# A change to a kernel

A Trainium2 kernel in raw Bass. Each change is traced through the code before it is run; then its result is given, and at the end why.

## The inputs

From the reference program:

~~~python
D_MODEL = 1024
BATCH = 1
SEQ = 512
DEPTH = 1
DEC_BATCH = 8
DEC_SEQ = 16
PAST_LEN = 256
CHUNK = 64
N_META = 16
META_CHUNK = -1
Q_BLOCK = 128
D_CONV = D_MODEL
CONV_W = 3
N_HEADS = 8
D_QK = 64
D_V = 2 * D_QK
D_ATTN = N_HEADS * D_V
PROJ_SIZES = (D_CONV, D_CONV, D_CONV, N_HEADS * 2 * D_QK, N_HEADS * 2 * D_QK, D_ATTN, D_MODEL, D_MODEL)
PROJ_SPLITS = (D_CONV, 2 * D_CONV, 3 * D_CONV, 3 * D_CONV + N_HEADS * 2 * D_QK, 3 * D_CONV + N_HEADS * 4 * D_QK, 3 * D_CONV + N_HEADS * 4 * D_QK + D_ATTN, 3 * D_CONV + N_HEADS * 4 * D_QK + D_ATTN + D_MODEL)
D_PROJ = 3 * D_CONV + N_HEADS * 4 * D_QK + D_ATTN + 2 * D_MODEL
N_GROUPS = 4
EXP_PER_GROUP = 8
N_EXPERTS = N_GROUPS * EXP_PER_GROUP
TOP_K_INNER = 2
D_EXPERT = D_MODEL // 4
ALPHA = (2.0 * DEPTH) ** 0.25
BETA = (8.0 * DEPTH) ** -0.25
LN_EPS = 1e-5
RMS_EPS = 1e-5
kernel_name = 'hybrid_conv_diffattn_hmoe_stream_step'
_drawn_inputs = setup_inputs
def setup_inputs(seed: int = 0) -> dict:
    key = jax.random.key(seed)
    ks = jax.random.split(key, 24)
    nrm = jax.random.normal
    f32 = jnp.float32
    return {
        'x_prompt': nrm(ks[0], (BATCH, SEQ, D_MODEL), f32),
        'x_sample': nrm(ks[1], (DEC_BATCH, DEC_SEQ, D_MODEL), f32),
        'cache_k': nrm(ks[2], (DEPTH, DEC_BATCH, N_META + PAST_LEN, N_HEADS, 2 * D_QK), f32),
        'cache_v': nrm(ks[3], (DEPTH, DEC_BATCH, N_META + PAST_LEN, N_HEADS, D_V), f32),
        'state_conv': nrm(ks[4], (DEPTH, DEC_BATCH, CONV_W - 1, D_CONV), f32),
        'meta_tokens': nrm(ks[5], (N_META, D_MODEL), f32),
        'w_in': nrm(ks[6], (DEPTH, D_MODEL, D_PROJ), f32) * D_MODEL ** -0.5,
        'conv_w': nrm(ks[7], (DEPTH, CONV_W, D_CONV), f32) * CONV_W ** -0.5,
        'lambda_qk': nrm(ks[8], (DEPTH, 4, D_QK), f32) * 0.1,
        'subln_g': 1.0 + 0.02 * nrm(ks[9], (DEPTH, D_V), f32),
        'w_branch': nrm(ks[10], (DEPTH, 2, D_CONV, D_MODEL), f32) * D_CONV ** -0.5,
        'w_out': nrm(ks[11], (DEPTH, D_MODEL, D_MODEL), f32) * (D_MODEL ** -0.5 * BETA),
        'ln1_g': 1.0 + 0.02 * nrm(ks[12], (DEPTH, D_MODEL), f32),
        'ln1_b': 0.02 * nrm(ks[13], (DEPTH, D_MODEL), f32),
        'w_group': nrm(ks[14], (DEPTH, D_MODEL, N_GROUPS), f32) * D_MODEL ** -0.5,
        'b_group': 0.01 * nrm(ks[15], (DEPTH, N_GROUPS), f32),
        'w_router': nrm(ks[16], (DEPTH, D_MODEL, N_EXPERTS), f32) * D_MODEL ** -0.5,
        'b_router': 0.01 * nrm(ks[17], (DEPTH, N_EXPERTS), f32),
        'w_gate_up': nrm(ks[18], (DEPTH, N_EXPERTS, D_MODEL, 2 * D_EXPERT), f32) * D_MODEL ** -0.5,
        'w_down': nrm(ks[19], (DEPTH, N_EXPERTS, D_EXPERT, D_MODEL), f32) * (D_EXPERT ** -0.5 * BETA),
        'ln2_g': 1.0 + 0.02 * nrm(ks[20], (DEPTH, D_MODEL), f32),
        'ln2_b': 0.02 * nrm(ks[21], (DEPTH, D_MODEL), f32),
    }
def setup_inputs(seed=0):
    import zlib
    import numpy as np
    out = dict(_drawn_inputs(seed))
    spreads = {}
    factors = {'subln_g': 6.148, 'b_group': 174.034, 'b_router': 8.0, 'ln2_g': 25.573, 'ln2_b': 23.831}
    for name, (base, spread) in spreads.items():
        noise = np.random.default_rng([zlib.crc32(name.encode()), seed]).standard_normal(out[name].shape)
        drawn = base * np.exp(spread * noise) if base else spread * noise
        out[name] = jnp.asarray(drawn.astype(out[name].dtype))
    for name, factor in factors.items():
        out[name] = (out[name] * factor).astype(out[name].dtype)
    return out
~~~

## The kernel

This version passes the check below. Parts that the changes do not touch are left out, as marked.

~~~python
from contextlib import ExitStack
import concourse.bass as bass
import numpy as np
from concourse import mybir
F32 = mybir.dt.float32
F32R = mybir.dt.float32r
U32 = mybir.dt.uint32
I32 = mybir.dt.int32
ALU = mybir.AluOpType
ACT = mybir.ActivationFunctionType
AX = mybir.AxisListType
P = 128
D = 1024
KT = D // P
META, SEQ, STREAMS, NEW, PAST = 16, 512, 8, 16, 256
SAMPLE = STREAMS * NEW
T = META + SEQ + SAMPLE
TOK = SEQ + SAMPLE
HALF = T // 2
TB = TOK // P
# ... lines 21 to 25 left out
LAM_INIT = 0.2
ALPHA = 2.0 ** 0.25
EPS = 1e-5
# ... lines 29 to 34 stand in the diff
ROUND = 1.5 * 2 ** 23
NONE = 1 << 15
COL = {"h": 0, "bg": D, "cg": 2 * D, "q": 3 * D, "k": 4 * D, "v": 5 * D, "gc": 6 * D, "ga": 7 * D}
UNITS = ["h", "cg", "bg", "gc", "ga", "k", "v", "q"]
NU = len(UNITS)
C_ID, C_SPREAD, C_MASK, C_UPPER = 0, 128, 384, 640
C_GROUP, C_EXPERT, C_BLOCK, C_FIRST, C_SIGN, C_TOKEN, C_COLUMN = 768, 800, 832, 848, 880, 881, 892
C_END = C_COLUMN + P
def constants():
# ... lines 44 to 46 left out
    for g in range(2):
        for r in range(P):
            s, q = 4 * g + r // 32, r % 16
            c[r, C_SPREAD + P * g + 16 * s + q] = 1.0
            c[r, C_MASK + P * g:C_MASK + P * (g + 1)] = np.where(row // 16 == s, 0.0, MASKED)
# ... lines 52 to 61 left out
def wait(eng, sem, value):
    if not isinstance(value, int) or value > 0:
        eng.wait_ge(sem, value)
def slab(nc, ctx, name, floats):
    base = (nc.sbuf_base + 31) // 32 * 32
    ctx.enter_context(nc.sbuf_tensor(name, [P, floats], F32))
    return lambda name, shape, dt, at: nc.alloc_sbuf_tensor_at(name, shape, dt, offset=base + 4 * at)
def project_and_attend(nc, d, keep):
    with ExitStack() as ctx:
        sb = lambda name, shape, dt=F32: ctx.enter_context(nc.sbuf_tensor(name, shape, dt))
        pb = lambda name, shape: ctx.enter_context(nc.psum_tensor(name, shape, F32))
        sem = lambda name: ctx.enter_context(nc.semaphore(name))
# ... lines 74 to 76 left out
        w_hi, w_lo = sb("w_hi", [P, 2, KT, P], F32R), sb("w_lo", [P, 2, KT, P], F32R)
# ... lines 78 to 101 left out
        x_rows = [buf[:, 8 * n:8 * n + 8, :].rearrange("p a b -> p (a b)") for buf in (k_cache, v_cache) for n in range(2)]
# ... lines 103 to 107 left out
        square, root, ones, eps, gain = sb("square", [P, TOK]), sb("root", [P, TOK]), sb("ones", [P, P]), sb("eps", [P, 1]), sb("gain", [P, 2])
# ... lines 109 to 114 left out
        ident = const[:, C_ID:C_ID + P]
# ... lines 116 to 121 left out
        s = {n: sem("a_" + n) for n in names}
        x_in = [sem(f"a_x_in{b}") for b in range(TB)]
        w_in_sem = [sem("a_w_in0"), sem("a_w_in1")]
        gate_stored = [sem("a_gate_stored0"), sem("a_gate_stored1")]
        gate_in = [sem("a_gate_in0"), sem("a_gate_in1")]
        evicted = [sem("a_evicted0"), sem("a_evicted1")]
# ... lines 128 to 217 left out
        def _(pe):
# ... lines 219 to 303 left out
            def turn_cache(i, f):
                if f % 2 == 0:
                    bank, full, free, n = bank_t, "t_full", "t_free", fill_t(i, f // 2)
                else:
                    bank, full, free, n = bank_o, "o_full", "o_free", fill_o(i, f // 2) + 1
# ... lines 309 to 437 left out
        def _(act):
# ... lines 439 to 510 left out
            def take_turned(i, b):
                act.wait_ge(s["t_full"], fill_t(i, T_PROMPT + b) + 1)
                act.copy(mixT[:, 0:b + 1, P * b:P * (b + 1)], bank_t[:, 0:P * (b + 1)].rearrange("p (t q) -> p t q", q=P))
                cols = slice(P * b, P * (b + 1))
                act.copy(mixT_meta[0:32, cols], meta_T[b]).then_inc(s["t_free"], 1)
# ... lines 516 to 519 left out
            def take_rows(i, n):
                if n == 0:
                    wait(act, s["kv_stored"], 96 * i)
                rows = (k_rows, v_rows)[n]
# ... lines 524 to 633 left out
        def _(v):
# ... lines 635 to 637 left out
                v.tensor_tensor(w_lo[:, u % 2], w_raw[:, u % 2], w_hi[:, u % 2].bitcast(F32), ALU.subtract).then_inc(s["split_lo"], 1)
# ... lines 639 to 674 left out
            def evict_cg(i):
# ... lines 676 to 687 left out
                for t in (2, 1, 0):
                    tap = taps[:, bass.ds(i, 1), t:t + 1].rearrange("p a b -> p (a b)")
                    to = conv[:, SEQ:TOK].rearrange("p (s q) -> p s q", q=NEW)
# ... lines 691 to 749 left out
            def take_turned(i, b):
                v.wait_ge(s["t_free"], fill_t(i, T_PROMPT + b) + 1)
                cols = slice(P * b, P * (b + 1))
                v.tensor_tensor(mixT_meta[32:64, cols], meta_T[b], mixT_meta[0:32, cols].bitcast(F32),
                                ALU.subtract).then_inc(s["mix_meta_lo"], 1)
                v.tensor_copy(mixT_meta[64:96, cols], mixT_meta[0:32, cols].bitcast(F32)).then_inc(s["mix_meta_copied"], 1)
# ... lines 756 to 765 left out
            def norm(i):
# ... lines 767 to 770 left out
                v.scalar_tensor_tensor(y, y, gain[:, 1:2], root[:], ALU.mult, ALU.mult).then_inc(s["normed"], 1)
            def split_conv():
                for k in range(KT):
                    v.wait_ge(s["yc_hi_done"], k + 1)
                    v.tensor_tensor(x_lo[:, k, 0:TOK], yc[:, k], x_hi[:, k, 0:TOK].bitcast(F32), ALU.subtract).then_inc(s["yc_lo_done"], 1)
            def split_head(k):
                v.wait_ge(s["ya_hi_done"], k + 1)
                v.tensor_tensor(ya_lo[:, k], ya[:, k], ya_hi[:, k].bitcast(F32), ALU.subtract).then_inc(s["ya_lo_done"], 1)
            def evict_branch(br, m, par):
                n = BRANCH[br] + m
                v.wait_ge(s["gate_ready"], KT * br + m + 1)
                for half in range(2):
                    cols = slice(TOK // 2 * half, TOK // 2 * (half + 1))
                    v.wait_ge(s["half_done"], 2 * n + half + 1)
                    to = one(yc, m, cols) if br == 0 else gated[:, cols]
                    v.tensor_tensor(to, bank_u[half][:, 0:TOK // 2], gate[:, par, cols], ALU.mult).then_inc(evicted[half], 1)
            def norm_and_evict(i):
# ... lines 788 to 797 left out
                v.scalar_tensor_tensor(y, y, gain[:, 1:2], root[:], ALU.mult, ALU.mult).then_inc(s["normed"], 1)
# ... lines 799 to 853 left out
            def second_branch(q, par, end):
# ... lines 855 to 859 left out
                if end:
                    v.wait_ge(s["gate_ready"], 2 * KT)
                    for half in range(2):
# ... lines 863 to 866 left out
                        v.tensor_tensor(one(yc, m, cols), gated[:, cols], one(yc, m, cols), ALU.add).then_inc(s["merged_done"], 1)
                        v.wait_ge(s["merged_hi"], m + half + 1)
                        v.tensor_tensor(one(x_lo, m, cols), one(yc, m, cols), one(x_hi, m, cols).bitcast(F32), ALU.subtract)
# ... lines 870 to 872 left out
                v.tensor_tensor(one(yc, m), gated, one(yc, m), ALU.add).then_inc(s["merged_done"], 1)
                v.wait_ge(s["merged_hi"], m + 1)
                v.tensor_tensor(one(x_lo, m), one(yc, m), one(x_hi, m).bitcast(F32), ALU.subtract)
            turns(v, body, second_branch)
def route(nc, d, keep):
    with ExitStack() as ctx:
        sb = lambda name, shape, dt=F32: ctx.enter_context(nc.sbuf_tensor(name, shape, dt))
        sem = lambda name: keep["sem"]("r_" + name)
        m_hi, m_lo, const, h = keep["x_hi"], keep["x_lo"], keep["const"], keep["h"]
        eid, hot, over, expd, weights, soft = keep["eid"], keep["hot"], keep["over"], keep["expd"], keep["weights"], keep["soft"]
        ident = const[:, C_ID:C_ID + P]
        up, down = keep["up_raw"][0], keep["down_raw"][0]
        w_raw = [keep["w_out_raw"][:, k, :] for k in range(2)]
        w_raw += keep["w_out_late"] + [up[:, 2 * k:2 * k + 2, :].rearrange("p a n -> p (a n)") for k in range(3)]
# ... lines 887 to 898 stand in the diff
        ones = sb("ones1", [P, P])
        above_count, spare_f = sb("above_count", [1, EXPERTS, TB - 1]), sb("spare_f", [1, 1])
        column, choice_id = keep["column"], sb("choice_id", [P, 2 * TB])
        work, rank = sb("work", [P, 2, 2, EXPERTS]), sb("rank", [P, 2, TB])
        place, of_block = sb("place", [P, TB, 2, P]), sb("of_block", [P, TB, 2, 2 * EXPERTS])
        empty = sb("empty", [P, 2 * EXPERTS])
        choice, token = keep["choice"], keep["token"]
        ps = keep["ps"]
# ... lines 907 to 922 stand in the diff
            for k in range(2, 4):
                sp.dma_start(x_rows[:, k - 2], d["x_prompt"][0, P * (k - 2):P * (k - 1), :]).then_inc(x_loaded[k - 2], 16)
# ... lines 925 to 934 stand in the diff
            sp.wait_ge(split_lo, KT)
# ... lines 936 to 942 stand in the diff
                sp.dma_start(d["h_rows"][P * b:P * (b + 1), :], h[:, b, :]).then_inc(h_stored[b % 2], 16)
            sp.wait_ge(h_ready, 2 * TB)
            sp.dma_start(d["h_rows"][P * (TB - 1):TOK, :], h[:, TB - 1, :]).then_inc(h_stored[(TB - 1) % 2], 16)
            load_expert(1)
            sp.dma_start(keep["ln2_g"], d["ln2_g"].to_broadcast((P, D))).then_inc(keep["ln2_in"], 16)
# ... lines 948 to 958 stand in the diff
                        pe.matmul(out, m_hi[:, k, rows], w_hi[:, k, cols], start=(k == 0), stop=False)
                        pe.matmul(out, m_lo[:, k, rows], w_hi[:, k, cols], start=False, stop=False)
# ... lines 961 to 985 stand in the diff
                          start=(b == 0), stop=True, skip_group_check=True)
                out = bank_c[:, EXPERTS * (b + 1):EXPERTS * (TB + 1)].rearrange("p (t e) -> p t e", e=EXPERTS)
                pe.matmul(out, ones[:], both[:, b:b + 1, :].to_broadcast((P, TB - b, EXPERTS)),
                          start=False, stop=True, skip_group_check=True).then_inc(prefixed, 1)
            def table(b):
                pe.wait_ge(placed, 2 * (b + 1))
                if b < TB - 1:
                    pe.wait_ge(blocks_placed, b + 1)
                for n in range(2):
                    last = pe.matmul(bank_table[:, 0:2 * EXPERTS], place[:, b, n, :], of_block[:, b, n, :],
                                     start=(b == 0 and n == 0), stop=(b == TB - 1 and n == 1))
                if b == TB - 1:
                    last.then_inc(table_done, 1)
# ... lines 999 to 1027 stand in the diff
                act.wait_ge(w_loaded[k], 16)
                act.copy(w_hi[:, k], w_raw[k]).then_inc(split_hi, 1)
# ... lines 1030 to 1048 stand in the diff
            for x in range(2):
                act.copy(down_hi[:, 0, x, :], down_raw[:, x, :]).then_inc(keep["down_hi_done"], 1)
# ... lines 1051 to 1062 stand in the diff
                for n in range(2):
                    for x, which in enumerate((TB * n + b, b)):
# ... lines 1065 to 1075 stand in the diff
            for j in range(2):
                g.indirect_dma_start(out=keep["rows"][:, j, :], out_offset=None, in_=d["h_rows"],
                                     in_offset=bass.IndirectOffsetOnAxis(ap=token[:, j:j + 1], axis=0),
                                     bounds_check=TOK - 1, oob_is_err=False).then_inc(rows_in[j], 16)
        def vector(v):
            for k in range(KT):
# ... lines 1082 to 1129 stand in the diff
                v.max_index(idx8[:], top8[:], masked[:])
                v.tensor_tensor(shifted[:, b, 4:5], top8[:, 1:2], top8[:, 0:1], ALU.subtract).then_inc(shifted_ready, 1)
                v.drain()
                v.tensor_copy(picks[:, b, :], idx8[:, 0:2]).then_inc(picked, 1)
                v.drain()
                for n in range(2):
                    v.tensor_scalar(hot[:, n, b, :], const[:, C_EXPERT:C_EXPERT + EXPERTS], picks[:, b, n:n + 1], None, ALU.is_equal)
                v.drain()
                v.tensor_tensor(both[:, b, :], hot[:, 0, b, :], hot[:, 1, b, :], ALU.add).then_inc(both_ready, 1)
            def select(b0, b1):
                n = b1 - b0
                v.wait_ge(prefixed, b1)
                ahead = bank_c[:, EXPERTS * b0:EXPERTS * b1].rearrange("p (a b e) -> p a b e", a=1, e=EXPERTS).to_broadcast((P, 2, n, EXPERTS))
                v.tensor_tensor(work[:, :, 0:n, :], hot[:, :, b0:b1, :], ahead, ALU.mult)
                v.drain()
                v.tensor_reduce(rank[:, :, b0:b1], work[:, :, 0:n, :], AX.X, ALU.add)
                v.drain()
# ... lines 1147 to 1165 stand in the diff
            v.drain()
            v.tensor_tensor(soft[:, 2, :], soft[:, 0, :], soft[:, 1, :], ALU.mult)
            v.drain()
            v.reciprocal(weights[:, 0, :], soft[:, 2, :])
# ... lines 1170 to 1174 left out
            v.scalar_tensor_tensor(token[:, 0:EXPERTS], bank_table[:, EXPERTS:2 * EXPERTS], -1.0, empty[:, EXPERTS:2 * EXPERTS], ALU.add, ALU.add).then_inc(token_ready, 1)
            v.scalar_tensor_tensor(choice[:, 0:EXPERTS], bank_table[:, 0:EXPERTS], -1.0, empty[:, 0:EXPERTS], ALU.add, ALU.add)
            v.tensor_copy(over[:], bank_c[:, 0:EXPERTS * (TB + 1)].rearrange("p (b e) -> p b e", e=EXPERTS))
            v.drain()
            v.tensor_tensor(above_count[:], over[0:1, TB:TB + 1, :].rearrange("p a e -> p e a").to_broadcast((1, EXPERTS, TB - 1)),
                            const[0:1, C_FIRST + 1:C_FIRST + TB].rearrange("p (a x) -> p a x", a=1).to_broadcast((1, EXPERTS, TB - 1)), ALU.is_gt)
            v.drain()
            v.tensor_reduce(spare_f[:], above_count[:], AX.XY, ALU.add)
# ... lines 1183 to 1185 left out
            for x in range(3):
                t = slice(2 * x, 2 * x + 2)
                v.wait_ge(keep["up_hi_done"], x + 1)
                v.tensor_tensor(up_lo[:, t, :], keep["up_raw"][0][:, t, :], up_hi[:, t, :].bitcast(F32), ALU.subtract).then_inc(keep["up_lo_done"], 1)
        return {"sync": sync, "tensor": tensor, "scalar": scalar, "gpsimd": gpsimd, "vector": vector}
def run_experts(nc, d, keep):
    with ExitStack() as ctx:
        sb = lambda name, shape, dt=F32: ctx.enter_context(nc.sbuf_tensor(name, shape, dt))
        sem = lambda name: keep["sem"]("e_" + name)
        const, eid = keep["const"], keep["eid"]
        ident = const[:, C_ID:C_ID + P]
        up_raw, down_raw, (up_hi, up_lo), (down_hi, down_lo) = keep["up_raw"], keep["down_raw"], keep["up_parts"], keep["down_parts"]
        rows, y_rows = keep["rows"], keep["y_rows"]
# ... lines 1199 to 1205 left out
        two = lambda n: [sem(n + "0"), sem(n + "1")]
        rows_in, y_stored = keep["rows_in"], two("y_stored")
        up_in, down_in, up_hi_done, up_lo_done, down_hi_done, down_lo_done = (
            keep[n] for n in ("up_in", "down_in", "up_hi_done", "up_lo_done", "down_hi_done", "down_lo_done"))
        (up_used, down_used, x_turned, x_hi_done, x_lo_done,
         silu_done, act_done, a_turned, a_hi_done, a_lo_done, y_taken) = (sem(n) for n in (
             "up_used", "down_used", "x_turned",
             "x_hi_done", "x_lo_done", "silu_done", "act_done", "a_turned", "a_hi_done", "a_lo_done", "y_taken"))
        spare_laid, spare_table, spare_ready = (sem(n) for n in ("spare_laid", "spare_table", "spare_ready"))
# ... lines 1215 to 1226 left out
        free = y_rows[:].rearrange("p a n -> p (a n)")
        cut = lambda at, n: free[:, at:at + n]
        place = cut(0, 2 * TB * P).rearrange("p (n b c) -> p n b c", n=2, c=P)
# ... lines 1230 to 1245 left out
        def sync(sp):
            def body(j, n, par, first, left):
# ... lines 1248 to 1257 left out
                wait(sp, up_lo_done, 4 * j - 4)
                sp.dma_start(up_raw[par][:].rearrange("p (a b) n -> p a (b n)", b=2), up).then_inc(up_in[par], 16)
                wait(sp, down_lo_done, 2 * j - 2)
# ... lines 1261 to 1267 left out
        def gpsimd(g):
            def gather(j):
                wait(g, x_turned, 2 * (j - 1))
# ... lines 1271 to 1290 left out
        def tensor(pe):
            def turn_rows(j, n, par):
                pe.wait_ge(rows_in[par], 16 * (n + 1))
                for half in range(2):
                    wait(pe, x_lo_done, 2 * j - 1 + half)
                    for k in range(4):
                        kk = 4 * half + k
# ... lines 1298 to 1366 left out
        def scalar(act):
            def split_up(j, n, par, parts=range(4)):
                act.wait_ge(up_in[par], 16 * (n + 1))
                for x in parts:
                    wait(act, up_used, 4 * j - 3 + x)
                    act.copy(up_hi[:, 2 * x:2 * x + 2, :], up_raw[par][:, 2 * x:2 * x + 2, :]).then_inc(up_hi_done, 1)
# ... lines 1373 to 1414 left out
        def vector(v):
            def split_up(j, par, parts=range(4)):
                for x in parts:
                    v.wait_ge(up_hi_done, 4 * j + x + 1)
                    s = slice(2 * x, 2 * x + 2)
                    v.tensor_tensor(up_lo[:, s, :], up_raw[par][:, s, :], up_hi[:, s, :].bitcast(F32), ALU.subtract).then_inc(up_lo_done, 1)
# ... lines 1421 to 1506 left out
def combine(nc, d, keep):
    with ExitStack() as ctx:
        sb = lambda name, shape, dt=F32: ctx.enter_context(nc.sbuf_tensor(name, shape, dt))
        sem = lambda name: keep["sem"]("c_" + name)
        h = keep["h"]
        ln_g, ln_b, small_in = keep["ln2_g"], keep["ln2_b"], keep["ln2_in"]
        diag, diag_alpha = keep["diag"], keep["diag_alpha"]
        stats, mv, scratch, eps = keep["stats2"], keep["mv2"], keep["scratch2"], keep["eps2"]
# ... lines 1515 to 1517 left out
        summed, var_ready, root_done, taken, scaled, rescaled, y_ready, last_ready, y_stored = (sem(n) for n in (
            "summed", "var_ready", "root_done", "taken", "scaled", "rescaled", "y_ready", "last_ready", "y_stored"))
        halves = [slice(512 * x, 512 * (x + 1)) for x in range(2)]
# ... lines 1521 to 1560 left out
        def vector(v):
# ... lines 1562 to 1568 left out
            def center(b):
                y = picked[:, b, 0, :]
                if b < LAST:
                    v.scalar_tensor_tensor(y, bank_y[b % 4], mv[:, b, 0:1], ln_g, ALU.subtract, ALU.mult).then_inc(taken, 1)
                else:
                    for cols in halves:
                        v.scalar_tensor_tensor(y[:, cols], bank_y[b % 4][:, cols], mv[:, b, 0:1], ln_g[:, cols], ALU.subtract, ALU.mult)
                v.wait_ge(root_done, b + 1)
                v.reciprocal(scratch[:, b, 1:2], scratch[:, b, 0:1])
                v.drain()
                if b < LAST:
                    v.sem_inc(scaled, 1)
                else:
                    for cols in halves:
                        v.scalar_tensor_tensor(y[:, cols], y[:, cols], scratch[:, b, 1:2], ln_b[:, cols], ALU.mult, ALU.add).then_inc(last_ready, 1)
# ... lines 1584 to 1588 left out
def program(nc, d):
    with ExitStack() as ctx:
        sb = lambda name, shape, dt=F32: ctx.enter_context(nc.sbuf_tensor(name, shape, dt))
        x_place = slab(nc, ctx, "x_slab", 2 * KT * T)
        x_hi, x_lo = x_place("x_hi", [P, KT, T], F32R, 0), x_place("x_lo", [P, KT, T], F32R, KT * T)
        keep = {"x_hi": x_hi, "x_lo": x_lo, "const": sb("const_sb", [P, C_COLUMN]), "yc": sb("yc", [P, KT, TOK]), "ya": sb("ya", [P, KT, TOK]),
                "weights": sb("weights", [P, 2, TB]), "soft": sb("soft", [P, 3, TB]), "expd": sb("expd", [P, TB, 8]), "eid": sb("eid", [1, SPARE + 1], I32),
                "choice": sb("choice", [P, BLOCKS], U32), "token": sb("token", [P, BLOCKS], U32)}
# ... lines 1597 to 1600 left out
        sem = lambda name: ctx.enter_context(nc.semaphore(name))
# ... lines 1602 to 1606 left out
        free = keep["ya"][:].rearrange("p k t -> p (k t)")
        keep["w_out_late"] = [free[:, D * k:D * (k + 1)] for k in range(3)]
        keep.update(ln2_g=free[:, 0:D], ln2_b=free[:, D:2 * D], ln2_in=sem("ln2_in"))
        late = free[:, 3 * D:5 * D]
        small = sb("small2", [P, TB * 18 + 1])
        keep.update(diag=late[:, 0:2 * TB * P].rearrange("p (b n c) -> p b n c", b=TB, n=2), diag_alpha=late[:, 2 * TB * P:2 * TB * P + P],
                    diag_ready=sem("diag_ready"), spare_counted=sem("spare_counted"), sem=sem,
                    stats2=small[:, 0:12 * TB].rearrange("p (b x) -> p b x", b=TB), mv2=small[:, 12 * TB:14 * TB].rearrange("p (b x) -> p b x", b=TB),
                    scratch2=small[:, 14 * TB:18 * TB].rearrange("p (b x) -> p b x", b=TB), eps2=small[:, 18 * TB:18 * TB + 1])
        project_and_attend(nc, d, keep)
        banks = ctx.enter_context(nc.psum_tensor("banks", [P, 8 * 512], F32))
        keep["ps"] = lambda x, n=1: banks[:, 512 * x:512 * (x + n)]
        keep["rows_in"] = [sem("rows_in0"), sem("rows_in1")]
        with nc.sbuf_tensor("hot", [P, 2, TB, EXPERTS], F32) as hot, nc.sbuf_tensor("over", [P, TB + 1, EXPERTS], F32) as over, \
                nc.sbuf_tensor("column", [P, P], F32) as column, \
                nc.sbuf_tensor("first_up", [P, KT, 512], F32) as up, nc.sbuf_tensor("first_down", [P, 2, D], F32) as down, \
                nc.sbuf_tensor("w_hi_space", [P, KT * D], F32R) as w_hi, nc.sbuf_tensor("w_lo_space", [P, KT * D], F32R) as w_lo:
# ... lines 1624 to 1667 left out
    for name, shape in OUTPUTS.items():
# ... lines 1669 to 1672 left out
~~~

## The check

Each version is built for the chip and then run in the instruction-level simulator with its race detector on. The run must end, and the outputs must be finite and agree with the reference within bounds. A version can fail by a data race, a semaphore race, a deadlock, NaN or inf, wrong values, a read of memory that it has not written, or a refusal by the build. The simulator fills memory that was never written with NaN and refuses most reads of bytes that still belong to an earlier tile.

## Change 1, to the kernel above

~~~diff
--- before.py
+++ after.py
@@ -29,6 +29,7 @@
 SCALE = 64 ** -0.5
 MASKED = -1e30
 EXPERTS, PER_GROUP, GROUPS = 32, 8, 4
+ROUTED, ROUTED_AT = 8 + EXPERTS, 8
 DE = 256
 SPARE = (2 * TOK) // (P + 1)
 BLOCKS = EXPERTS + SPARE
@@ -887,12 +888,14 @@
         w_hi, w_lo = (keep[n][:].rearrange("p (k n) -> p k n", n=D) for n in ("w_hi_space", "w_lo_space"))
         x_rows = sb("rx_rows", [P, 2, D])
         free = keep["ya"][:].rearrange("p k t -> p (k t)")
-        pre, hT = free[:, 0:2 * D].rearrange("p (b n) -> p b n", n=D), free[:, 2 * D:3 * D].rearrange("p (k c) -> p k c", k=KT)
+        pre, preT = free[:, 0:2 * D].rearrange("p (b n) -> p b n", n=D), free[:, 2 * D:3 * D].rearrange("p (k c) -> p k c", k=KT)
         ln_g, ln_b = free[:, 3 * D:4 * D], free[:, 4 * D:5 * D]
-        w_router, b_router = sb("w_router_sb", [P, KT, 36]), sb("b_router_sb", [P, 36])
-        stats, mv, scratch, eps = sb("stats", [P, 12]), sb("mv", [P, 2]), sb("scratch1", [P, 4]), sb("eps1", [P, 1])
-        logits = sb("logits", [P, EXPERTS])
-        group8, top8, idx8 = sb("group8", [P, 8]), sb("top8", [P, 8]), sb("idx8", [P, 8], U32)
+        w_router, b_router, ln_rows = sb("w_router_sb", [P, KT, ROUTED]), sb("b_router_sb", [P, ROUTED]), sb("ln_rows", [2 * KT, P])
+        w_scaled = sb("w_scaled", [P, KT, ROUTED])
+        folded, fold_in = sb("folded", [P, 2, ROUTED]), sb("fold_in", [P, 2, ROUTED])
+        stats, mv, root, rstd, eps = sb("stats", [P, 12]), sb("mv", [P, TB, 2]), sb("root1", [P, TB]), sb("rstd", [P, TB]), sb("eps1", [P, 1])
+        raw_logits, logits = sb("raw_logits", [P, ROUTED]), sb("logits", [P, ROUTED])
+        top8, idx8 = sb("top8", [P, 8]), sb("idx8", [P, 8], U32)
         group_f, picks = sb("group_f", [P, 1]), sb("picks", [P, TB, 2])
         masked, both = sb("masked", [P, EXPERTS]), sb("both", [P, TB, EXPERTS])
         shifted = sb("shifted", [P, TB, 8])
@@ -907,16 +910,21 @@
         bank = [[ps(0), ps(1)], [ps(6), ps(5)]]
         bank_h, bank_l, bank_c = [ps(2), ps(3)], ps(4), ps(7)
         bank_table = bank[1][0]
-        tile_logits = lambda b: bank_l[:, 64 * b:64 * b + 36] if b < TB - 1 else bank_h[0][:, 0:36]
+        tile_logits = lambda b: bank_l[:, 64 * b:64 * b + ROUTED] if b < TB - 1 else bank_h[0][:, 0:ROUTED]
+        weighted_bias = place[:].rearrange("p b n c -> p (b n c)")[:, 0:KT * ROUTED].rearrange("p (k n) -> p k n", k=KT)
         w_loaded, rows_in = keep["w_out_in"], keep["rows_in"]
         x_loaded, h_stored = ([sem(f"{n}{x}") for x in range(2)] for n in ("x_loaded", "h_stored"))
-        small_in, split_hi, split_lo, out_done, taken = (sem(n) for n in ("small_in", "split_hi", "split_lo", "out_done", "taken"))
-        var_ready, root_done, h_ready, h_turned, h_taken, logits_done, logits_taken = (sem(n) for n in (
-            "var_ready", "root_done", "h_ready", "h_turned", "h_taken", "logits_done", "logits_taken"))
+        small_in, split_hi, split_lo, strip_done, pre_ready = (sem(n) for n in ("small_in", "split_hi", "split_lo", "strip_done", "pre_ready"))
+        var_ready, root_done, rstd_ready, h_ready, pre_turned, turned_taken, logits_done, logits_taken = (sem(n) for n in (
+            "var_ready", "root_done", "rstd_ready", "h_ready", "pre_turned", "turned_taken", "logits_done", "logits_taken"))
+        centered, rescaled = sem("centered"), sem("rescaled")
+        halves = [slice(512 * x, 512 * (x + 1)) for x in range(2)]
+        ln_turned, fold_ready, fold_done = sem("ln_turned"), sem("fold_ready"), sem("fold_done")
+        ln_columns = bank_c[:, 2 * ROUTED:2 * ROUTED + 2 * KT]
         picked, shifted_ready, both_ready, prefixed, blocks_placed, placed, table_done, token_ready, consts_done = (sem(n) for n in (
             "picked", "shifted_ready", "both_ready", "prefixed", "blocks_placed", "placed", "table_done", "token_ready", "consts_done"))
         exp_done, weights_ready = sem("exp_done"), sem("weights_ready")
-        SMALL = 16 * 7
+        SMALL = 16 * 9
         def sync(sp):
             for k in range(5, KT):
                 sp.dma_start(w_raw[k], d["w_out"][0, P * k:P * (k + 1), :]).then_inc(w_loaded[k], 16)
@@ -925,10 +933,12 @@
             sp.dma_start(column[:], d["const"][:, C_COLUMN:C_END]).then_inc(small_in, 16)
             sp.dma_start(ln_g, d["ln1_g"].to_broadcast((P, D))).then_inc(small_in, 16)
             sp.dma_start(ln_b, d["ln1_b"].to_broadcast((P, D))).then_inc(small_in, 16)
-            sp.dma_start(b_router[:, 0:4], d["b_group"].to_broadcast((P, 4))).then_inc(small_in, 16)
-            sp.dma_start(b_router[:, 4:36], d["b_router"].to_broadcast((P, 32))).then_inc(small_in, 16)
-            sp.dma_start(w_router[:, :, 0:4], d["w_group"][0].rearrange("(k p) n -> p k n", p=P)).then_inc(small_in, 16)
-            sp.dma_start(w_router[:, :, 4:36], d["w_router"][0].rearrange("(k p) n -> p k n", p=P)).then_inc(small_in, 16)
+            sp.dma_start(b_router[:, 0:GROUPS], d["b_group"].to_broadcast((P, GROUPS))).then_inc(small_in, 16)
+            sp.dma_start(b_router[:, ROUTED_AT:ROUTED], d["b_router"].to_broadcast((P, EXPERTS))).then_inc(small_in, 16)
+            sp.dma_start(w_router[:, :, 0:GROUPS], d["w_group"][0].rearrange("(k p) n -> p k n", p=P)).then_inc(small_in, 16)
+            sp.dma_start(w_router[:, :, ROUTED_AT:ROUTED], d["w_router"][0].rearrange("(k p) n -> p k n", p=P)).then_inc(small_in, 16)
+            for x, name in enumerate(("ln1_g", "ln1_b")):
+                sp.dma_start(ln_rows[KT * x:KT * (x + 1), :], d[name].rearrange("o (k p) -> (o k) p", p=P)).then_inc(small_in, 16)
             def load_expert(e):
                 sp.dma_start(keep["up_raw"][e][:].rearrange("p (a b) n -> p a (b n)", b=2), d["w_gate_up"][0, e].rearrange("(a p b) n -> p a (b n)", p=P, b=2)).then_inc(keep["up_in"][e], 16)
                 sp.dma_start(keep["down_raw"][e][:], d["w_down"][0, e].rearrange("(k p) n -> p k n", p=P)).then_inc(keep["down_in"][e], 16)
@@ -936,7 +946,7 @@
             load_expert(0)
             for b in range(2, TB):
                 src = d["x_prompt"][0, P * b:P * (b + 1), :] if b < QB else d["x_sample"].rearrange("s q d -> (s q) d")
-                sp.wait_ge(taken, b - 1)
+                sp.wait_ge(pre_ready, 2 * (b - 1))
                 sp.dma_start(x_rows[:, b % 2], src).then_inc(x_loaded[b % 2], 16)
             for b in range(TB - 1):
                 sp.wait_ge(h_ready, 2 * (b + 1))
@@ -948,11 +958,21 @@
             sp.dma_start(keep["ln2_b"], d["ln2_b"].to_broadcast((P, D))).then_inc(keep["ln2_in"], 16)
         def tensor(pe):
             def out_rows(b):
-                wait(pe, taken, b - 1)
+                wait(pe, pre_ready, 2 * (b - 1))
+                rows = slice(P * b, P * (b + 1))
                 for k in range(KT):
-                    if k == 6 and b > 0:
-                        turn_h(b - 1)
-                    rows = slice(P * b, P * (b + 1))
+                    if b == 0 and k == 6:
+                        turn_ln()
+                    if b == 1 and k == 2:
+                        fold()
+                    if b > 1 and k == 1:
+                        prefix(b - 2)
+                    if b > 0 and k == 3:
+                        turn(b - 1, 0)
+                        turn(b - 1, 1)
+                    if b > 0 and k == 6:
+                        router(b - 1, 0)
+                        router(b - 1, 1)
                     strips = [(bank[b % 2][x][:], slice(512 * x, 512 * (x + 1))) for x in range(2)]
                     pe.wait_ge(split_hi, k + 1)
                     for out, cols in strips:
@@ -961,25 +981,51 @@
                     pe.wait_ge(split_lo, k + 1)
                     for out, cols in strips:
                         last = pe.matmul(out, m_hi[:, k, rows], w_lo[:, k, cols], start=False, stop=(k == KT - 1))
-                last.then_inc(out_done, 1)
-            def turn_h(b):
-                wait(pe, h_taken, 2 * b)
-                for half in range(2):
-                    pe.wait_ge(h_ready, 2 * b + half + 1)
-                    for k in range(4):
-                        kk = 4 * half + k
-                        last = pe.transpose(bank_h[half][:, P * k:P * (k + 1)], h[:, b, P * kk:P * (kk + 1)], ident)
-                    last.then_inc(h_turned, 1)
-            def router(b):
-                if b == 0:
-                    pe.wait_ge(small_in, SMALL)
-                elif b < TB - 1:
+                        if k == KT - 1:
+                            last.then_inc(strip_done, 1)
+            def out_rows_by_strip(b):
+                wait(pe, pre_ready, 2 * (b - 1))
+                rows = slice(P * b, P * (b + 1))
+                for x in range(2):
+                    out, cols = bank[b % 2][x][:], slice(512 * x, 512 * (x + 1))
+                    for k in range(KT):
+                        if x == 0 and k == 1:
+                            prefix(b - 2)
+                        if x == 0 and k == 3:
+                            turn(b - 1, 0)
+                            turn(b - 1, 1)
+                        if x == 0 and k == 6:
+                            router(b - 1, 0)
+                            router(b - 1, 1)
+                        if x == 1 and k == 5:
+                            prefix(b - 1)
+                        if x == 1 and k == 6:
+                            turn(b, 0)
+                        pe.matmul(out, m_hi[:, k, rows], w_hi[:, k, cols], start=(k == 0), stop=False)
+                        pe.matmul(out, m_lo[:, k, rows], w_hi[:, k, cols], start=False, stop=False)
+                        last = pe.matmul(out, m_hi[:, k, rows], w_lo[:, k, cols], start=False, stop=(k == KT - 1))
+                    last.then_inc(strip_done, 1)
+            def turn_ln():
+                pe.wait_ge(small_in, SMALL)
+                pe.transpose(ln_columns, ln_rows[:], ident[0:2 * KT, 0:2 * KT]).then_inc(ln_turned, 1)
+            def fold():
+                pe.wait_ge(fold_ready, 1)
+                pe.matmul(bank_c[:, 0:2 * ROUTED], ones[:], fold_in[:].rearrange("p x n -> p (x n)"), start=True, stop=True).then_inc(fold_done, 1)
+            def turn(b, half):
+                wait(pe, turned_taken, 2 * b)
+                pe.wait_ge(pre_ready, 2 * b + half + 1)
+                for k in range(4):
+                    kk = 4 * half + k
+                    last = pe.transpose(bank_h[half][:, P * k:P * (k + 1)], pre[:, b % 2, P * kk:P * (kk + 1)], ident)
+                last.then_inc(pre_turned, 1)
+            def router(b, half):
+                if half == 0 and 0 < b < TB - 1:
                     pe.wait_ge(logits_taken, b)
-                for k in range(KT):
-                    if k % 4 == 0:
-                        pe.wait_ge(h_taken, 2 * b + k // 4 + 1)
-                    last = pe.matmul(tile_logits(b), hT[:, k, :], w_router[:, k, :], start=(k == 0), stop=(k == KT - 1))
-                last.then_inc(logits_done, 1)
+                pe.wait_ge(turned_taken, 2 * b + half + 1)
+                for k in range(4 * half, 4 * half + 4):
+                    last = pe.matmul(tile_logits(b), preT[:, k, :], w_scaled[:, k, :], start=(k == 0), stop=(k == KT - 1))
+                if half == 1:
+                    last.then_inc(logits_done, 1)
             def prefix(b):
                 pe.wait_ge(both_ready, b + 1)
                 pe.matmul(bank_c[:, EXPERTS * b:EXPERTS * (b + 1)], const[:, C_UPPER:C_UPPER + P], both[:, b, :],
@@ -999,29 +1045,23 @@
             def keep_busy(n):
                 for _ in range(n):
                     pe.matmul(ps(5), w_lo[:, KT - 1, 0:P], w_lo[:, KT - 1, 0:512], start=True, stop=True)
-            for b in range(TB):
+            for b in range(TB - 1):
                 out_rows(b)
-                if b > 0:
-                    router(b - 1)
-                if b == 0:
-                    pe.wait_ge(consts_done, 1)
-                if b > 1:
-                    prefix(b - 2)
-            pe.wait_ge(taken, TB - 1)
+            out_rows_by_strip(TB - 1)
+            router(TB - 1, 0)
             table(0)
             table(1)
-            keep_busy(9)
-            turn_h(TB - 1)
-            router(TB - 1)
-            keep_busy(5)
-            prefix(TB - 2)
+            keep_busy(1)
+            turn(TB - 1, 1)
+            keep_busy(2)
+            router(TB - 1, 1)
             table(2)
-            keep_busy(6)
+            table(3)
+            keep_busy(11)
             prefix(TB - 1)
             keep_busy(4)
-            table(TB - 2)
             table(TB - 1)
-            keep_busy(22)
+            keep_busy(19)
             keep["keep_busy"] = keep_busy
         def scalar(act):
             for k in range(KT):
@@ -1030,19 +1070,32 @@
             up_raw, down_raw, (up_hi, _), (down_hi, _) = keep["up_raw"][0], keep["down_raw"][0], keep["up_parts"], keep["down_parts"]
             def split_up(x):
                 act.copy(up_hi[:, 2 * x:2 * x + 2, :], up_raw[:, 2 * x:2 * x + 2, :]).then_inc(keep["up_hi_done"], 1)
+            def take_turned(b, half):
+                act.wait_ge(pre_turned, 2 * b + half + 1)
+                wait(act, logits_done, b)
+                act.copy(preT[:, 4 * half:4 * half + 4, :], bank_h[half][:].rearrange("p (k c) -> p k c", k=4)).then_inc(turned_taken, 1)
+            def take_root(b):
+                act.wait_ge(var_ready, b + 1)
+                act.activation(root[:, b:b + 1], mv[:, b, 1:2], ACT.Sqrt, bias=eps[:, 0:1], scale=1.0).then_inc(root_done, 1)
+            def rescale(b):
+                act.wait_ge(rstd_ready, b + 1)
+                for x, cols in enumerate(halves):
+                    act.wait_ge(centered, 2 * b + x + 1)
+                    act.activation(h[:, b, cols], h[:, b, cols], ACT.Copy, scale=rstd[:, b:b + 1]).then_inc(rescaled, 1)
             act.wait_ge(consts_done, 1)
-            for b in range(TB):
-                if b == TB - 1:
-                    act.wait_ge(out_done, TB)
-                    act.wait_ge(keep["up_in"][0], 16)
-                    split_up(0)
-                    split_up(1)
-                act.wait_ge(var_ready, b + 1)
-                act.activation(scratch[:, 0:1], mv[:, 1:2], ACT.Sqrt, bias=eps[:, 0:1], scale=1.0).then_inc(root_done, 1)
-                for half in range(2):
-                    act.wait_ge(h_turned, 2 * b + half + 1)
-                    wait(act, logits_done, b)
-                    act.copy(hT[:, 4 * half:4 * half + 4, :], bank_h[half][:].rearrange("p (k c) -> p k c", k=4)).then_inc(h_taken, 1)
+            for b in range(TB - 1):
+                take_root(b)
+                take_turned(b, 0)
+                take_turned(b, 1)
+                rescale(b)
+            take_turned(TB - 1, 0)
+            act.wait_ge(strip_done, 2 * TB)
+            act.wait_ge(keep["up_in"][0], 16)
+            split_up(0)
+            take_turned(TB - 1, 1)
+            take_root(TB - 1)
+            rescale(TB - 1)
+            split_up(1)
             split_up(2)
             split_up(3)
             act.wait_ge(keep["down_in"][0], 16)
@@ -1051,12 +1104,13 @@
             act.wait_ge(shifted_ready, TB)
             act.activation(expd[:], shifted[:], ACT.Exp).then_inc(exp_done, 1)
             act.wait_ge(weights_ready, 1)
+            act.wait_ge(h_ready, 2 * TB)
             act.activation(keep["diag_alpha"], ident, ACT.Copy, scale=ALPHA)
             for b in range(TB):
                 for n in range(2):
                     last = act.activation(keep["diag"][:, b, n, :], ident, ACT.Copy, scale=weights[:, n, b:b + 1])
             last.then_inc(keep["diag_ready"], 1)
-            act.activation(scratch[:, 2:3], scratch[:, 0:1], ACT.Silu)
+            act.activation(root[:, 0:1], rstd[:, 0:1], ACT.Silu)
         def gpsimd(g):
             def blocks(b):
                 g.wait_ge(picked, b + 1)
@@ -1065,11 +1119,17 @@
                         last = g.tensor_scalar(of_block[:, b, n, EXPERTS * x:EXPERTS * (x + 1)], const[:, C_EXPERT:C_EXPERT + EXPERTS],
                                                picks[:, b, n:n + 1], choice_id[:, which:which + 1], ALU.is_equal, ALU.mult)
                 last.then_inc(blocks_placed, 1)
-            for b in range(TB - 2):
+            def add_bias(b):
+                for x, cols in enumerate(halves):
+                    g.wait_ge(rescaled, 2 * b + x + 1)
+                    g.tensor_tensor(h[:, b, cols], h[:, b, cols], ln_b[:, cols], ALU.add).then_inc(h_ready, 1)
+            g.wait_ge(small_in, SMALL)
+            for b in range(TB - 1):
+                add_bias(b)
                 blocks(b)
-            g.wait_ge(out_done, TB)
+            g.wait_ge(strip_done, 2 * TB)
             g.memset(keep["rows"][:], 0.0)
-            blocks(TB - 2)
+            add_bias(TB - 1)
             g.wait_ge(h_stored[0], 48)
             g.wait_ge(h_stored[1], 32)
             g.wait_ge(token_ready, 1)
@@ -1082,48 +1142,75 @@
                 v.wait_ge(split_hi, k + 1)
                 v.tensor_tensor(w_lo[:, k], w_raw[k], w_hi[:, k].bitcast(F32), ALU.subtract).then_inc(split_lo, 1)
             v.memset(ones[:], 1.0)
-            v.memset(group8[:], MASKED)
             v.memset(shifted[:], 0.0)
             v.tensor_scalar(choice_id[:], const[:, C_TOKEN:C_TOKEN + 2 * TB], 1.0, None, ALU.add)
             v.memset(keep["eps2"], EPS)
             v.memset(eps[:], EPS).then_inc(consts_done, 1)
             v.wait_ge(small_in, SMALL)
-            halves = [slice(512 * x, 512 * (x + 1)) for x in range(2)]
+            def fold():
+                v.memset(b_router[:, GROUPS:ROUTED_AT], MASKED)
+                v.memset(w_scaled[:], 0.0)
+                v.memset(weighted_bias, 0.0)
+                v.drain()
+                v.wait_ge(ln_turned, 1)
+                for cols in (slice(0, GROUPS), slice(ROUTED_AT, ROUTED)):
+                    shape = (P, KT, cols.stop - cols.start)
+                    for x, to in enumerate((w_scaled[:], weighted_bias)):
+                        v.tensor_tensor(to[:, :, cols], w_router[:, :, cols], ln_columns[:, KT * x:KT * (x + 1)].rearrange("p (k a) -> p k a", a=1).to_broadcast(shape), ALU.mult)
+                v.drain()
+                v.tensor_reduce(fold_in[:, 0, :], w_scaled[:].rearrange("p k n -> p n k"), AX.X, ALU.add)
+                v.tensor_reduce(fold_in[:, 1, :], weighted_bias.rearrange("p k n -> p n k"), AX.X, ALU.add)
+                v.drain()
+                v.sem_inc(fold_ready, 1)
+            def take_fold():
+                v.wait_ge(fold_done, 1)
+                v.tensor_scalar(folded[:, 0, :], bank_c[:, 0:ROUTED], -1.0, None, ALU.mult)
+                v.tensor_tensor(folded[:, 1, :], bank_c[:, ROUTED:2 * ROUTED], b_router[:], ALU.add)
+                v.drain()
+            def add_rows(b, x):
+                cols = halves[x]
+                v.wait_ge(strip_done, 2 * b + x + 1)
+                v.scalar_tensor_tensor(pre[:, b % 2, cols], x_rows[:, b % 2, cols], ALPHA, bank[b % 2][x][:], ALU.mult, ALU.add).then_inc(pre_ready, 1)
+            def count_rows(b, x):
+                v.bn_stats(stats[:, 6 * x:6 * x + 6], pre[:, b % 2, halves[x]])
+            def variance(b):
+                v.drain()
+                v.bn_aggr(mv[:, b, :], stats[:]).then_inc(var_ready, 1)
+            def invert(b):
+                v.wait_ge(root_done, b + 1)
+                v.reciprocal(rstd[:, b:b + 1], root[:, b:b + 1]).then_inc(rstd_ready, 1)
+                v.drain()
+            def center(b, x):
+                cols = halves[x]
+                v.scalar_tensor_tensor(h[:, b, cols], pre[:, b % 2, cols], mv[:, b, 0:1], ln_g[:, cols], ALU.subtract, ALU.mult).then_inc(centered, 1)
             def norm(b):
-                v.wait_ge(out_done, b + 1)
                 v.wait_ge(x_loaded[b % 2], 16 * (b // 2 + 1))
-                p = pre[:, b % 2, :]
-                for strip, cols in enumerate(halves):
-                    last = v.scalar_tensor_tensor(p[:, cols], x_rows[:, b % 2, cols], ALPHA, bank[b % 2][strip][:], ALU.mult, ALU.add)
-                last.then_inc(taken, 1)
-                v.drain()
-                for x, cols in enumerate(halves):
-                    v.bn_stats(stats[:, 6 * x:6 * x + 6], p[:, cols])
-                v.drain()
-                v.bn_aggr(mv[:], stats[:]).then_inc(var_ready, 1)
-                v.drain()
-                for cols in halves:
-                    v.scalar_tensor_tensor(p[:, cols], p[:, cols], mv[:, 0:1], ln_g[:, cols], ALU.subtract, ALU.mult)
-                v.wait_ge(root_done, b + 1)
-                v.reciprocal(scratch[:, 1:2], scratch[:, 0:1])
-                v.drain()
-                for cols in halves:
-                    v.scalar_tensor_tensor(h[:, b, cols], p[:, cols], scratch[:, 1:2], ln_b[:, cols], ALU.mult, ALU.add).then_inc(h_ready, 1)
+                for x in range(2):
+                    add_rows(b, x)
+                v.drain()
+                for x in range(2):
+                    count_rows(b, x)
+                variance(b)
+                v.drain()
+                center(b, 0)
+                invert(b)
+                center(b, 1)
             def pick(b):
                 v.wait_ge(logits_done, b + 1)
-                v.tensor_tensor(group8[:, 0:GROUPS], tile_logits(b)[:, 0:GROUPS], b_router[:, 0:GROUPS], ALU.add)
-                v.tensor_tensor(logits[:], tile_logits(b)[:, GROUPS:GROUPS + EXPERTS], b_router[:, GROUPS:GROUPS + EXPERTS], ALU.add).then_inc(logits_taken, 1)
-                v.drain()
-                v.max(top8[:], group8[:])
-                v.drain()
-                v.max_index(idx8[:], top8[:], group8[:])
-                v.tensor_tensor(shifted[:, b, 0:GROUPS], group8[:, 0:GROUPS], top8[:, 0:1].to_broadcast((P, GROUPS)), ALU.subtract)
+                v.scalar_tensor_tensor(raw_logits[:], folded[:, 0, :], mv[:, b, 0:1], tile_logits(b), ALU.mult, ALU.add).then_inc(logits_taken, 1)
+                v.drain()
+                v.scalar_tensor_tensor(logits[:], raw_logits[:], rstd[:, b:b + 1], folded[:, 1, :], ALU.mult, ALU.add)
+                v.drain()
+                v.max(top8[:], logits[:, 0:8])
+                v.drain()
+                v.max_index(idx8[:], top8[:], logits[:, 0:8])
+                v.tensor_tensor(shifted[:, b, 0:GROUPS], logits[:, 0:GROUPS], top8[:, 0:1].to_broadcast((P, GROUPS)), ALU.subtract)
                 v.drain()
                 v.tensor_copy(group_f[:], idx8[:, 0:1])
                 v.drain()
                 v.tensor_scalar(masked[:], const[:, C_GROUP:C_GROUP + EXPERTS], group_f[:, 0:1], MASKED, ALU.not_equal, ALU.mult)
                 v.drain()
-                v.tensor_tensor(masked[:], masked[:], logits[:], ALU.add)
+                v.tensor_tensor(masked[:], masked[:], logits[:, ROUTED_AT:ROUTED], ALU.add)
                 v.drain()
                 v.max(top8[:], masked[:])
                 v.drain()
@@ -1147,19 +1234,35 @@
                 for b in range(b0, b1):
                     for x in range(2):
                         v.tensor_scalar(place[:, b, x, :], column[:], rank[:, x, b:b + 1], None, ALU.is_equal).then_inc(placed, 1)
+            fold()
             norm(0)
-            for b in range(1, TB):
+            take_fold()
+            pick(0)
+            for b in range(1, TB - 1):
                 norm(b)
-                if b > 1:
-                    select(b - 2, b - 1)
-                pick(b - 1)
-            pick(TB - 1)
+                select(b - 1, b)
+                pick(b)
+            last = TB - 1
+            v.wait_ge(x_loaded[last % 2], 16 * (last // 2 + 1))
+            add_rows(last, 0)
+            v.drain()
+            count_rows(last, 0)
+            select(last - 1, last)
+            add_rows(last, 1)
+            v.drain()
+            count_rows(last, 1)
+            variance(last)
+            v.drain()
+            center(last, 0)
+            invert(last)
+            center(last, 1)
+            pick(last)
             b = TB - 1
             for n in range(2):
                 for x, which in enumerate((TB * n + b, b)):
                     v.tensor_scalar(of_block[:, b, n, EXPERTS * x:EXPERTS * (x + 1)], const[:, C_EXPERT:C_EXPERT + EXPERTS],
                                     picks[:, b, n:n + 1], choice_id[:, which:which + 1], ALU.is_equal, ALU.mult)
-            select(TB - 2, TB)
+            select(TB - 1, TB)
             v.wait_ge(exp_done, 1)
             v.tensor_reduce(soft[:, 0, :], expd[:, :, 0:GROUPS], AX.X, ALU.add)
             v.tensor_scalar(soft[:, 1, :], expd[:, :, 4], 1.0, None, ALU.add)
~~~

### Trace

**Step 1. Hunks.**
- Constants: ROUTED = 40, ROUTED_AT = 8.
- Buffers: `hT` becomes `preT`; `ln_rows`, `w_scaled`, `folded`, `fold_in`, `root`, `rstd`, `raw_logits` are new; `mv` is per tile; `group8` goes.
- Names: `weighted_bias` aliases `place`; `ln_columns` is bank_c[80:96]; new semaphores; SMALL = 144.
- sync: router loads move to columns 0:4 and 8:40; two `ln_rows` loads; x loads wait on `pre_ready`.
- tensor: per-strip signals, `turn_ln`, `fold`, `turn` of `pre`, split `router`, a strip-wise last tile, a new tail.
- scalar: `take_root`, `take_turned`, `rescale`, a wait on h_ready.
- gpsimd: `add_bias`, blocks 0..3.
- vector: `fold`, `take_fold`, a split norm, a new order of select and pick.

**Step 2. Algebra.** Here h = (pre − mean)·rstd·g + b. `w_scaled` holds g·w, `folded[:,0]` is −Σg·w and `folded[:,1]` is Σb·w + bias. `raw_logits` = folded0·mean + pre·(g·w), then times rstd plus folded1. This equals h·w + bias. The transpose of `ln_rows` puts g[128k+p] at column k, which matches `(k p) n -> p k n`. Columns 4:8 have zero weight and MASKED bias, so max over eight columns picks a real group. Only float32 rounding differs.

**Step 3. Unwritten bytes?** `w_router[:, :, 4:8]` is never loaded. The multiplies take only slices 0:4 and 8:40, while `w_scaled` and `weighted_bias` are memset whole and drained first. `b_router[4:8]` is memset before `take_fold`. small_in gets column, ln_g, ln_b, two biases, two weights and two rows: 9 loads, 144. Every new read has a writer.

**Step 4. Operand legality.** The fold multiply, `take_fold` and the `raw_logits` operation each have one PSUM input. GpSimd's `h + ln_b` is all SBUF. The small transpose is [16,128] against ident[0:16,0:16], giving [128,16]. All vector operands start at partition 0. `weighted_bias` needs 320 of 1280 floats of `place`, and vector's first `place` write, select(0,1), follows the drained reductions.

**Step 5. bank_c.** `turn_ln` runs in tile 0. Vector reads columns 80:96, drains, then signals fold_ready; only then does `fold` write 0:80. `take_fold` reads that. prefix(0) waits both_ready ≥ 1, which pick(0) raises after `take_fold`. Its start=True clears the bank's bits, as the Trainium skill's PSUM page states, so its second matmul overwrites 32:192. For tile b, select(b−1,b) comes before pick(b), and prefix(b) waits both_ready b+1. No prefix meets a select read. PE's dropped consts_done wait protected `ones`; fold_ready follows that memset and a drain.

**Step 6. First trips for deadlock.** out_rows(0) reaches `turn_ln`, releasing vector's fold; norm(0) then gets strip_done 1 and 2. out_rows(1) takes fold at k=2, turn(0) at k=3 with pre_ready 1 and 2, router(0) at k=6 after turned_taken 2. Vector does take_fold and pick(0). norm(1) gets strip_done 4. select(0,1) needs prefixed 1, which out_rows(2) gives at k=1, behind only pre_ready 2. pick(1) needs router(1), at k=6. For b=3, select(2,3) needs prefix(2), in the strip-wise tile at x=0, k=1, and pick(3) needs router(3), at k=6. Each is issued before PE needs a later vector result.

**Step 7. Last tile.** Strip 0 ends with strip_done 9. prefix(3) waits both_ready 4, available. turn(4,0) waits pre_ready 9 and turned_taken 8. Vector's select(3,4) needs prefixed 4, issued before that turn. Strip 1 gives 10, then add_rows(4,1) gives pre_ready 10. router(4,0) waits turned_taken 9. Tables 0 and 1 need placed 2 and 4, and blocks_placed 1 and 2. turn(4,1), ACT's copy (10), router(4,1), then logits_done 5. take_root(4) waits for turn(4,1), but PE does not wait for the root there. Tables 2 and 3 need placed 6 and 8 and blocks 4; prefix(4) needs both_ready 5; table(4) needs placed 10. There is no cycle.

**Step 8. PSUM reuse.** Does table(0) overwrite ps(6) before tile 3's sum is read? out_rows_by_strip(4) waits only for 6, yet turn(3,1) inside it waits pre_ready 8, which covers ps(6) and ps(5). tile_logits(4) lies in bank_h[0]; router(4,0) waits turned_taken 9, ACT's copy of that bank. Its group stays open across tables in ps(6), keep_busy in ps(5) and turn in ps(3), so its bits survive. add_rows(4,0) reads ps(0) while PE writes ps(1).

**Step 9. pre, preT, x_rows.** add_rows(b) overwrites pre of b−2; turn(b−2) precedes out_rows(b) on PE, and matmuls finish in order, so strip_done covers it. `take_turned` waits logits_done b before replacing preT. x load 2 waits pre_ready 2, load 4 waits 6. `w_out_late` shares this space, but vector has split every w_raw before norm, and ACT's own copies came earlier.

**Step 10. h and the shared end of ya.** centered, rescaled and h_ready carry each half vector → ACT → GpSimd, and stores wait 2(b+1). ln2 loads overwrite pre. h_ready 10 implies rescale(4), which follows take_turned(4,1) on ACT and hence turn(4,1). `diag_alpha` is late 1280:1408, inside ln_b, which GpSimd still reads; `act.wait_ge(h_ready, 2 * TB)` guards it. ln_g's last reader is center(4), before weights_ready. h_stored 48 and 32 follow add_bias(4), so GpSimd does not wait on itself.

**Step 11. Statistics.** Each chain of stats, mv and rstd has a drain or semaphore before its reader. The last tile's stats halves are separate, and `variance` drains first. ACT reads mv after var_ready, and `rescale` reads rstd after rstd_ready.

**Step 12. Space.** Growth in bytes: w_router 128, b_router 16, ln_rows 512, w_scaled 1280, folded and fold_in 640, mv 32, root and rstd 24 net, logits 32 + 160, group8 −32: 2792. Printed allocations alive in route come to about 203284; a separate 8192-byte `w_out_raw` would make 211476 against the skill's figure of about 208 KiB. Lines 1597 to 1606 are left out, so the total cannot be formed; this remains the chief doubt. Six net semaphores are added, also with an unseen total.

**Step 13. Weighing.** No race, cycle, stray read or wrong term was found. The riskiest new access is `diag_alpha` over ln_b while GpSimd adds the bias, closed by `act.wait_ge(h_ready, 2 * TB)`. Space and a near-tied route under changed rounding are the residual risks. The forecast is a pass.

Verdict before the run: it passes the check (chance of passing: 84 in 100).

### Result

The version passed the check. It also gave the right result on a Trainium2 chip.

## Why change 1 passed

A near version failed with a data race:

~~~text
PsumBankConflict: PSUM bank conflict (core 0): PE WRITE(banks) and the earlier DVE READ(banks) both use PSUM bank 7, partitions 0-31, and nothing orders them: the earlier instruction is DVE instruction #893 and engine PE is only synchronized with DVE instructions through #892.
Prior Instruction I-9045 : DVE TensorTensor wait:S[r_prefixed]>=1 out=[dt.float32@work_set:[[128, 128], [64, 2], [1, 32]]] in=[dt.float32@hot_set:[[320, 128], [160, 2], [1, 32]], dt.float32@banks_set+3584:[[4096, 128], [0, 2], [1, 32]]] op=AluOpType.mult 
[cut]
~~~

From that version to this one:

~~~diff
--- before.py
+++ after.py
@@ -1105,4 +1105,5 @@
             act.activation(expd[:], shifted[:], ACT.Exp).then_inc(exp_done, 1)
             act.wait_ge(weights_ready, 1)
+            act.wait_ge(h_ready, 2 * TB)
             act.activation(keep["diag_alpha"], ident, ACT.Copy, scale=ALPHA)
             for b in range(TB):
@@ -1240,6 +1241,6 @@
             for b in range(1, TB - 1):
                 norm(b)
+                select(b - 1, b)
                 pick(b)
-                select(b - 1, b)
             last = TB - 1
             v.wait_ge(x_loaded[last % 2], 16 * (last // 2 + 1))
~~~

The place most likely to break was PSUM bank 7, `bank_c`, written by `prefix(b)` on PE and read by `select` on the Vector engine. `prefix(b)` waits only on `pe.wait_ge(both_ready, b + 1)`, and `pick(b)` raises that count. In the loop over tiles 1 to 3, `select(b - 1, b)` stands before `pick(b)`. Its bank 7 read is therefore drained before the increment that releases `prefix(b)`.

The near version had `pick(b)` first. At b = 1, `pick(1)` raised both_ready to 2 and so released `prefix(1)`, while `select(0, 1)` still had bank 7 to read. The message names that read: a DVE mult waiting on `r_prefixed` >= 1, with PE synchronized only through #892 and the read being #893. That #892 is the both_ready increment is likely; the message does not name it. Reads and writes at different columns still conflict: the Trainium skill's PSUM page puts the unit at bank and 32-partition quadrant, and the message says the same of partitions 0-31.

The last tile runs `select(last - 1, last)` before `pick(last)`, and `select(TB - 1, TB)` follows the last prefix. The added h_ready wait in the same diff guards `diag_alpha` against GpSimd's `ln_b` reads. The message does not mention it, and a version lacking only that wait was not run.

The trace in hindsight. Step 5 decided it: "select(b−1,b) comes before pick(b), and prefix(b) waits both_ready b+1" is the ordering whose loss gave the near version its conflict. Step 13 named `diag_alpha` over `ln_b` as the riskiest access; that hazard is real by the code, but the near run's message points to the pair closed in step 5. Step 12 rested on left-out lines. Its growth recounts to 2792 bytes and its printed allocations to 203284, and the build's success settles the space and semaphore doubts. The pass also settles the near-tied route doubt of step 13 for the inputs tested.

To carry over. When Vector work is reordered around a PSUM bank that TensorE refills, find which Vector increment releases each refill and check that every earlier read of that bank, at any column, completes before it.
